# A change to a kernel

A Trainium2 kernel in raw Bass. Each change is traced through the code before it is run; then its result is given, and at the end why.

## The inputs

From the reference program:

~~~python
D_MODEL = 1024
BATCH = 1
SEQ = 512
DEPTH = 1
DEC_BATCH = 8
DEC_SEQ = 8
PAST_LEN = 1024
PAGE_SIZE = 128
N_META = 16
HA = 4
DQK = 64
DVA = 128
HB = 4
DKB = 128
DVB = 128
CONV_W = 4
CHUNK = 64
QA_W = HA * 2 * DQK
KA_W = HA * 2 * DQK
VA_W = HA * DVA
CONV_DIM = HB * DKB * 2 + HB * DVB
Z_W = HB * DVB
PROJ_W = QA_W + KA_W + VA_W + CONV_DIM + Z_W + 2 * HB
MIX_W = HA * DVA + HB * DVB
HP = 8
NK = 128
N_EXPERTS = NK * NK
DPK = 256
PEER_TOPK = 16
PEER_BLOCK = 128
Q_BLOCK = 128
EPS = 1e-6
kernel_name = 'hymba_diffattn_gdn_peer_step'
_drawn_inputs = setup_inputs
def setup_inputs(seed: int = 0) -> dict:
    key = jax.random.key(seed)
    ks = jax.random.split(key, 32)
    f32 = jnp.float32
    def nrm(k, shape, s):
        return jax.random.normal(k, shape, f32) * s
    n_pages = PAST_LEN // PAGE_SIZE
    n_used = DEC_BATCH * n_pages
    n_pool = n_used + (n_used + 3) // 4
    page_table = jax.random.permutation(ks[6], n_pool)[:n_used].reshape(DEC_BATCH, n_pages).astype(jnp.int32)
    a_log = jnp.log(jax.random.uniform(ks[16], (DEPTH, HB), f32, 1.0, 16.0))
    dt = jnp.exp(jax.random.uniform(ks[17], (DEPTH, HB), f32, math.log(1e-3), math.log(1e-1)))
    dt_bias = dt + jnp.log(-jnp.expm1(-dt))
    return {
        'x_prompt': nrm(ks[0], (BATCH, SEQ, D_MODEL), 1.0),
        'x_sample': nrm(ks[1], (DEC_BATCH, DEC_SEQ, D_MODEL), 1.0),
        'cache_k': nrm(ks[2], (DEPTH, n_pool, PAGE_SIZE, HA, 2 * DQK), 1.0),
        'cache_v': nrm(ks[3], (DEPTH, n_pool, PAGE_SIZE, HA, DVA), 1.0),
        'state_ssm': nrm(ks[4], (DEPTH, DEC_BATCH, HB, DVB, DKB), 0.1),
        'state_conv': nrm(ks[5], (DEPTH, DEC_BATCH, CONV_W - 1, CONV_DIM), 1.0),
        'page_table': page_table,
        'meta_tokens': nrm(ks[7], (N_META, D_MODEL), 1.0),
        'norm1': 1.0 + nrm(ks[8], (DEPTH, D_MODEL), 0.05),
        'w_in': nrm(ks[9], (DEPTH, D_MODEL, PROJ_W), D_MODEL ** -0.5),
        'conv_w': nrm(ks[10], (DEPTH, CONV_W, CONV_DIM), CONV_W ** -0.5),
        'q_norm': 1.0 + nrm(ks[11], (DEPTH, DQK), 0.05),
        'k_norm': 1.0 + nrm(ks[12], (DEPTH, DQK), 0.05),
        'lam_q1': nrm(ks[13], (DEPTH, DQK), 0.1),
        'lam_k1': nrm(ks[14], (DEPTH, DQK), 0.1),
        'lam_q2': nrm(ks[15], (DEPTH, DQK), 0.1),
        'lam_k2': nrm(ks[18], (DEPTH, DQK), 0.1),
        'attn_subln': 1.0 + nrm(ks[19], (DEPTH, DVA), 0.05),
        'a_log': a_log,
        'dt_bias': dt_bias,
        'gdn_norm': 1.0 + nrm(ks[20], (DEPTH, DVB), 0.05),
        'w_out': nrm(ks[21], (DEPTH, MIX_W, D_MODEL), MIX_W ** -0.5),
        'norm2': 1.0 + nrm(ks[22], (DEPTH, D_MODEL), 0.05),
        'peer_wq': nrm(ks[23], (DEPTH, D_MODEL, HP * DPK), D_MODEL ** -0.5),
        'peer_keys': nrm(ks[24], (DEPTH, HP, 2, NK, DPK // 2), (DPK // 2) ** -0.5),
        'peer_u': nrm(ks[25], (DEPTH, N_EXPERTS, D_MODEL), D_MODEL ** -0.5),
        'peer_v': nrm(ks[26], (DEPTH, N_EXPERTS, D_MODEL), 0.3),
    }
def setup_inputs(seed=0):
    import zlib
    import numpy as np
    out = dict(_drawn_inputs(seed))
    spreads = {}
    factors = {'lam_q2': 4.916}
    for name, (base, spread) in spreads.items():
        noise = np.random.default_rng([zlib.crc32(name.encode()), seed]).standard_normal(out[name].shape)
        drawn = base * np.exp(spread * noise) if base else spread * noise
        out[name] = __import__('jax').numpy.asarray(drawn.astype(out[name].dtype))
    for name, factor in factors.items():
        out[name] = (out[name] * factor).astype(out[name].dtype)
    return out
~~~

## The kernel

This version passes the check below. Parts that the changes do not touch are left out, as marked.

~~~python
from contextlib import ExitStack
import numpy as np
import concourse.bass as bass
from concourse import mybir
from concourse.alu_op_type import AluOpType as ALU
F32 = mybir.dt.float32
I32 = mybir.dt.int32
U32 = mybir.dt.uint32
ACT = mybir.ActivationFunctionType
AX = mybir.AxisListType
D = 1024
KC = D // 128
SEQ, META = 512, 16
NPOS = META + SEQ
DB, DS = 8, 8
NSAMP = DB * DS
PAST, PAGE = 1024, 128
NPG = PAST // PAGE
NH = 4
DQ = 64
HD = 128
HW = NH * HD
CONV_W = 4
CONV = 3 * HW
CHUNK = 64
PT = SEQ // 128
NT = PT + 1
MROW = NSAMP
LAST = NSAMP + META
TOK = PT * 128 + LAST
ROWS = [128] * PT + [LAST]
OUT_ROWS = [128] * PT + [NSAMP]
EPS = 1e-6
NEG = -1.0e30
HP, NK, TOPK = 8, 128, 16
SLOTS = HP * TOPK
SETS = 2 * HP
LAM_INIT = 0.8 - 0.6
SLOPES = [2.0 ** (-(8.0 / NH) * (h + 1)) for h in range(NH)]
QC, KCOL, VC, CC, ZC, BC = 0, HW, 2 * HW, 3 * HW, 3 * HW + CONV, 4 * HW + CONV
HOME = (1, 0, 2)
SECTIONS = [("conv", CC, HW), ("conv", CC + HW, HW), ("conv", CC + 2 * HW, HW),
            ("z", ZC, HW), ("v", VC, HW), ("k", KCOL, HW), ("q", QC, HW)]
NSEC = len(SECTIONS)
PRE_PROMPT = CONV_W - 1
PRE_SAMPLE = PRE_PROMPT + NPOS
PRE_STEP = DS + CONV_W - 1
PRE_ROWS = PRE_SAMPLE + DB * PRE_STEP
LEVELS = 6
LAST_LEVELS = 4
ORDER = [PT] + list(range(PT))
UNITS = [(g, t) for g in range(NSEC) for t in ORDER]
Z0, V0, K0 = 3 * NT, 4 * NT, 5 * NT
LATE = K0 + NT + 3
PIECES = 6
NPAIR = DB // 2
RING = 7
DIAGS = 4
WEIGH, SUM, USED = 0.4, 1.3, 1.5
ZONE = KC * HW + 4 * NK
FRONT = 12832
NEVER = 1.0e9
def tables():
    p = np.arange(128)[:, None]
    t = np.arange(128)[None, :]
    stay = {"ident": (p == t).astype(np.float32), "ident_twice": (p % NSAMP == np.arange(NSAMP)[None, :]).astype(np.float32),
            "iota": np.tile(np.arange(TOPK, dtype=np.float32)[None, :], (128, 1))}
    early = {}
    u = np.arange(META + SEQ)[None, :]
    dist = META + p - (u - (SEQ - 128))
    stay["distance"] = np.where(dist >= 0, -dist, NEG).astype(np.float32)
    r = np.arange(128)
    slope = np.array(SLOPES)[(r // 16) % NH][:, None]
    tok = (r % DS)[:, None]
    stay["bias_past"] = (-slope * np.abs(PAST + tok - np.arange(PAST)[None, :])).astype(np.float32)
    new = []
    for pair in range(DB // 2):
        seq = 2 * pair + (r // 64)[:, None]
        key = np.arange(NSAMP)[None, :]
        d = tok - key % DS
        new.append(np.where((key // DS == seq) & (d >= 0), -slope * d, NEG).astype(np.float32))
    stay["bias_new"] = np.concatenate(new, axis=1)
    col = np.arange(64)[None, :]
    rr = r[:, None]
    stay["fold"] = ((col // 32 == rr // 64) & ((col // 8) % NH == (rr // 16) % NH)
                    & (col % 8 == rr % 8)).astype(np.float32)
    tok32 = np.arange(32)[None, :]
    stay["pick"] = np.concatenate([(rr // 32 == tok32 // DS) & ((rr // DS) % NH == h) & (rr % DS == tok32 % DS) for h in range(NH)], axis=1).astype(np.float32)
    early["first"] = ((rr // 8) % 2 == 0).astype(np.float32)
    early["second"] = ((rr // 8) % 2 == 1).astype(np.float32)
    group_p = p // CHUNK
    group_l = np.where(p < NSAMP, p // DS, np.where(p < LAST, 100, 200 + p))
    for name, g, home in (("prompt", group_p, stay), ("last", group_l, early)):
        same = g == g.T
        home[f"upto_{name}"] = (same & (p <= t)).astype(np.float32)
        home[f"outside_{name}"] = np.where(same & (p <= t), 0.0, NEG).astype(np.float32)
        early[f"after_{name}"] = (same & (p > t)).astype(np.float32)
        for lv in range(LEVELS if name == "prompt" else LAST_LEVELS):
            size = 1 << lv
            m = same & (p // (2 * size) == t // (2 * size)) & (p % (2 * size) < size) & (t % (2 * size) >= size)
            home[f"level{lv}_{name}"] = m.astype(np.float32)
    early["ones"] = np.ones((128, 128), np.float32)
# ... lines 103 to 106 left out
def columns(table):
    out, at = {}, 0
    for name, a in table.items():
        out[name] = (at, a.shape[1])
        at += a.shape[1]
    return out, at
STAY, EARLY = tables()
STAY_AT, NSTAY = columns(STAY)
EARLY_AT, NEARLY = columns(EARLY)
class Count:
    def __init__(self, eng):
        self.eng, self.n = eng, {}
    def inc(self, ins, sem):
        ins.then_inc(sem, 1)
        self.n[sem.name] = self.n.get(sem.name, 0) + 1
        return self.n[sem.name]
    def done(self, ins, sem):
        self.eng.wait_ge(sem, self.inc(ins, sem))
class Stream:
    def __init__(self, steps):
        self.steps = steps
        self.due = next(steps, NEVER)
def advance(streams, until):
    while min(s.due for s in streams) <= until:
        s = min(streams, key=lambda s: s.due)
        s.due = next(s.steps, NEVER)
def early_at(k):
    return -5000.0 + k
def unit_len(n):
    return 6.9 if n < Z0 else 11.1 if n < LATE else 9.0
def unit_at(n):
    if n < Z0:
        return early_at(22 + 6.9 * n + (10 if n >= NT else 0))
    if n < LATE:
        return early_at(135 + 11.1 * (n - Z0))
    return -77 + 9.0 * (n - LATE)
def after(n, k):
    return unit_at(n) + unit_len(n) + k
def conv_at(m):
    return after(m, 13)
def gdn_at(u, k):
    if u < 2:
        return early_at(126 + 104 * u + 2.2 * k)
    return SLOTS * (u - 2) + 1 + 1.0 * k
def turn_at(u):
    n = K0 + u + (2 if u <= NT else 1 if u < 2 * NT - 1 else 0)
    return after(n, -0.05 if u in (NT + 1, 2 * NT - 1) else -0.1)
def gdn_out_at(u, k):
    return gdn_at(u, (37 if u == 0 else 36) + k)
def past_at(p, k):
    return SLOTS * (PT - 1) + 2 + 15 * p + 0.85 * k
def att_at(n, k):
    return SLOTS * (n - 1) + (50 + 1.1 * k if n < PT else 64 + 0.7 * (k - 16))
def route_at(n, k):
    return SLOTS * (n - 1) + (74 if n < PT else 66) + 1.05 * k
def choose_at(n, pair, k):
    return SLOTS * (n - 1) + (101 if n < PT else 108) + 14 * pair + k
def hybrid_step(nc: bass.Bass, i, o, stay_table, early_table):
    ctx = ExitStack()
    with ctx:
        def keep(name, shape, dt=F32):
            return ctx.enter_context(nc.sbuf_tensor("sb_" + name, shape, dt))
        def stage(names):
            out = {}
            with ExitStack() as s:
                for name, (shape, dt) in names.items():
                    out[name] = s.enter_context(nc.sbuf_tensor("sb_" + name, shape, dt))
            return out
        def sem(name):
            return nc.alloc_semaphore(name)
        stay = keep("stay", [128, NSTAY])
        minus_half = keep("minus_half", [128, 16])
        kT = keep("kT", [128, NH, TOK])
        vtok = keep("vtok", [128, NT, HW])
        vmeta = keep("vmeta", [META, HW])
        qS = keep("qS", [128, NH, NSAMP])
        qt = keep("qt", [128, NH, 128])
        ga = keep("ga", [128, HD])
        lam = keep("lam", [128, 4])
        sgn = keep("sgn", [128, 2])
        hres = keep("hres", [128, 2, D])
        obl = keep("obl", [NSAMP, HW])
        ST = keep("ST", [128, 2, NH, HD])
        kqv = keep("kqv", [128, 3, NH, HD])
        zg = keep("zg", [128, HW])
        g_all = keep("g_all", [128, NT, NH])
        beta_all = keep("beta_all", [128, NT, NH])
        bG = keep("bG", [128, NT, NH])
        nG = keep("nG", [128, 112])
        eG = keep("eG", [128, 112])
        oss, oms, ors = (keep(name, [128, NH]) for name in ("oss", "oms", "ors"))
        def st(name, rows=128, width=None):
            at, w = STAY_AT[name]
            return stay[0:rows, at:at + (width or w)]
        V = [128, NH, HD]
        B = stage({
            "kb": (V, F32), "qg": (V, F32), "vb": (V, F32), "kd": (V, F32), "kbg": (V, F32), "knT": (V, F32), "kqT": ([128, NH, 2, 128], F32),
            "wq": ([128, 2, NH, 128], F32), "DT": (V, F32), "APT": ([128, NH, 2, 128], F32), "MT": ([128, 2, NH, HD], F32), "X": (V, F32), "XT": (V, F32),
            "Y": (V, F32), "U": (V, F32), "dl": (V, F32),
        })
        R = stage({"zone": ([128, 2, ZONE], F32), "rT": ([128, KC, 128], F32)})
        keep("room", [128, 2 * ZONE + KC * 128])
        F = stage({
            "early": ([128, NEARLY], F32), "xin": ([128, 2, D], F32), "xn": ([128, 2, D], F32), "sS": ([128, NH, DB, HD], F32), "oT": ([128, 2, NH, NSAMP], F32),
            "cs": ([128, 3, HW], F32), "bss": ([128, 8], F32), "bms": ([128, 8], F32), "brs": ([128, 8], F32),
            "ss": ([128, NT], F32), "ms": ([128, NT], F32), "rstd": ([128, NT], F32),
            "ba": ([128, NT, 2 * NH], F32), "ta": ([128, NT, NH], F32), "tb": ([128, NT, NH], F32), "tc": ([128, NT, NH], F32),
            "dtb": ([128, NH], F32), "nega": ([128, NH], F32), "gw": ([NSAMP, DB, NH], F32), "lam4": ([128, 4, DQ], F32),
        })
        G = stage({
            "xn2": ([128, 2, D], F32), "q2T": ([128, 2, 4, 128], F32), "gain2": ([128, D], F32),
            "score": ([128, 4, 4, NK], F32),
            "S": ([128, 2, PAST + NSAMP], F32), "wT": ([128, 2, SEQ], F32), "wTm": ([META, 2, 128], F32),
            "fold": ([128, 64], F32), "dm": ([128, 1], F32), "dZ": ([128, 1], F32),
            "nm": ([128, 2, 2], F32), "Z": ([128, 2, 2], F32), "rz": ([128, 2, 2], F32),
            "ass": ([128, NH], F32), "ams": ([128, NH], F32), "ars": ([128, NH], F32), "pages": ([1, DB * NPG], I32),
            "ss2": ([128, NT], F32), "ms2": ([128, NT], F32), "rstd2": ([128, NT], F32),
            "eidx": ([128, 2, SLOTS], U32), "best": ([128, 2 * TOPK], F32), "gate": ([128, 2, SLOTS], F32),
            "gmax": ([128, 2, TOPK], F32), "gsum": ([128, 2], F32),
            "top": ([128, 4, TOPK], F32), "tix": ([128, 4, TOPK], U32), "tixf": ([128, 4, TOPK], F32),
            "cand": ([128, 2, TOPK * TOPK], F32), "cix": ([128, 2, TOPK], U32), "cab": ([128, 2, 2, TOPK], U32),
            "cabf": ([128, 2, 2, TOPK], F32), "oh": ([128, 4 * TOPK, TOPK], F32),
            "h": ([128, 8], F32), "gel": ([128, 8], F32), "ew": ([128, 8], F32), "diag": ([128, DIAGS, 128], F32),
        })
        keep("front", [128, FRONT])
        F.update(stage({
            "xnT": ([128, KC, TOK], F32), "w": ([128, PIECES, KC // 4, HW], F32), "wba": ([128, KC, 2 * NH], F32), "raw": ([128, 2, HW], F32), "qkn": ([128, 2, HW], F32),
            "qst": ([128, 2, HW], F32), "gain_q": ([128, DQ], F32), "gain_k": ([128, DQ], F32), "gn": ([128, HD], F32),
            "ss8": ([128, 2, 8], F32), "ms8": ([128, 2, 8], F32), "rstd8": ([128, 2, 8], F32),
        }))
        G.update(stage({"uv": ([128, RING, 2 * D], F32)}))
        baT = R["rT"][0:2 * NH, :, :].rearrange("p k r -> p (k r)")[:, 0:TOK]
        gain1 = F["cs"][:, 0:2, :].rearrange("p a n -> p (a n)")
        squares = F["qkn"][:, :, :].rearrange("p a n -> p (a n)")
        zrow = F["qst"][0:PRE_PROMPT, 0, :]
        xin = [F["xin"][:, 0, :], F["xin"][:, 1, :], hres[:, 0, :], hres[:, 1, :]]
        cv = [x.rearrange("p a (j n) -> p (a j) n", j=2) for x in (F["xin"][:, :, :], hres[:, :, :])]
        cw = F["xn"][:, :, :].rearrange("p a (j n) -> p (a j) n", j=2)
        sST = hres[:, 0, :].rearrange("p (b v) -> p b v", b=DB)
        kdw = hres[0:NSAMP, 1, :].rearrange("p (b k) -> p b k", b=DB)
        def ea(name, rows=128, width=None):
            at, w = EARLY_AT[name]
            return F["early"][0:rows, at:at + (width or w)]
        bank = [ctx.enter_context(nc.psum_tensor(f"bank{b}", [128, 512], F32)) for b in range(8)]
        pre = nc.dram_tensor("pre_conv", [PRE_ROWS, CONV], F32).ap()
        kqv_sp = nc.dram_tensor("kqv_spilled", [NT, 128, 3 * HW], F32).ap()
        z_sp = nc.dram_tensor("z_spilled", [NT, 128, HW], F32).ap()
        q_sp = nc.dram_tensor("q_spilled", [PT, 128, HW], F32).ap()
# ... lines 255 to 288 left out
        s_conv = sem("conv_steps")
# ... lines 290 to 295 left out
        s_bap = sem("small_columns_projected")
        s_bac = sem("small_columns_copied")
# ... lines 298 to 337 left out
        PAIR_BANKS = ((3, 4, 5), (6, 7, 2))
        samp_rows = pre[PRE_SAMPLE:, :].rearrange("(b r) c -> b r c", r=PRE_STEP)
        def levels(u):
            return LAST_LEVELS if u == 0 else LEVELS
        def applied(u):
            return 2 * (2 * (levels(u) - 1) - 1)
        def chunks(u):
            return [(MROW, META, 72)] if u == 0 else [(0, CHUNK, 32 + NH * (u - 1)), (CHUNK, CHUNK, 48 + NH * (u - 1))]
        def before(u, per):
            return sum(per(m) for m in range(u))
        def nchunk(u):
            return 1 if u == 0 else 2
        def gate_cols(u):
            return (64, 68) if u == 0 else (NH * (u - 1), 16 + NH * (u - 1))
        def token_cols(t):
            return [(0, 128, META + 128 * t)] if t < PT else [(0, NSAMP, NPOS), (MROW, META, 0)]
        def out_rows(t):
            return [(0, 128, True, META + 128 * t)] if t < PT else [(0, NSAMP, False, 0), (MROW, META, True, 0)]
        def pre_rows(t):
            if t < PT:
                r = PRE_PROMPT + META + 128 * t
                return [(0, 128, pre[r:r + 128, :])]
            return [(0, NSAMP, samp_rows[:, CONV_W - 1:, :]), (MROW, META, pre[PRE_PROMPT:PRE_PROMPT + META, :])]
        def raw_count(n):
            return sum(2 if m % NT == 0 and m < 3 * NT else 1 for m in range(n % 2, n + 1, 2))
        def conv_loads(m):
            return sum(CONV_W if k % NT else 2 * CONV_W for k in range(m % 2, m + 1, 2))
        def spill_count(m):
            return sum(k % NT > 0 for k in range(m % 3, m + 1, 3))
        def kst_count(n):
            return sum(2 if m == 0 else 1 for m in range(n % 2, n + 1, 2))
# ... lines 369 to 378 left out
        def entry_bank(kind, n):
            e = entry_of[kind, n]
            return e % 2, e // 2
# ... lines 382 to 388 left out
        def weights_half(part):
            return R["zone"][:, part % 2, 0:KC * HW].rearrange("p (k n) -> p k n", k=KC)
        def keys_half(part):
            return R["zone"][:, part % 2, KC * HW:ZONE].rearrange("p (s n) -> p s n", s=4)
        def cache_quarter(q):
            at = (q % 2) * 4 * HW
            return R["zone"][:, q // 2, at:at + 4 * HW].rearrange("p (g n) -> p g n", g=4)
# ... lines 396 to 435 left out
        s_gtd = sem("gate_steps")
        s_uv = [sem(f"expert_rows{j}") for j in range(RING)]
        s_h = sem("activations")
        s_dg = sem("slot_weight_steps")
# ... lines 440 to 443 left out
        def slots(t):
            return SLOTS if t < PT else SLOTS // 2
        def pairs(t):
            return slots(t) // (2 * TOPK)
        def pairs_before(t):
            return sum(pairs(m) for m in range(t))
        ALL = [(t, n) for t in range(NT) for n in range(slots(t))]
        def added_here(m):
            t, n = ALL[m]
            return t < PT and (n % 5 == 4 or t + 1 == PT and n % 5 == 1)
        def added_before(m):
            return sum(added_here(k) for k in range(m))
        def weight_steps(m):
            return 3 * m - added_before(m)
        with nc.Block() as block:
            @block.sync
            def _(sp):
                quarter_k = KC // 4 * HW
                def x_loads():
                    for n, t in enumerate(ORDER):
                        yield early_at((0, 0.2, 0.4, 0.5, 4)[n])
                        if n == 4:
                            sp.wait_ge(s_xn, 1)
                        if t < PT:
                            sp.dma_start(xin[n % 4], i["x_prompt"][0, 128 * t:128 * t + 128, :]).then_inc(s_x[n % 4], 16)
                        else:
                            sp.dma_start(xin[n % 4][0:NSAMP], i["x_sample"].rearrange("b s d -> (b s) d")).then_inc(s_x[n % 4], 16)
                            sp.dma_start(xin[n % 4][MROW:LAST], i["meta_tokens"]).then_inc(s_x[n % 4], 16)
                def tables_loads():
                    yield early_at(0.1)
                    sp.dma_start(st("ident"), stay_table[:, 0:128]).then_inc(s_ident, 16)
                    yield early_at(1.3)
                    sp.dma_start(stay[:, 128:], stay_table[:, 128:]).then_inc(s_tables, 16)
                    yield early_at(1.25)
                    sp.dma_start(F["wba"][:, :, :], i["w_ba"]).then_inc(s_tables, 16)
                    yield early_at(1.35)
                    sp.dma_start(F["early"][:, :], early_table).then_inc(s_tables, 16)
                    yield early_at(40)
                    for h in range(NH):
                        sp.dma_start(F["sS"][:, h, :, :], i["state_ssm"][0, :, h].rearrange("b v k -> v b k")).then_inc(s_sS, 16)
# ... lines 484 to 524 left out
                def spills(m):
                    yield conv_at(m) + (9.5 if m < 2 * NT else 4.7)
                    sec, n = divmod(m, NT)
                    if m < 2 * NT:
                        sp.wait_ge(s_nrm, m + 1)
                    else:
                        sp.wait_ge(s_cs, m + 1)
                    sp.dma_start(kqv_sp[ORDER[n]][:, HW * HOME[sec]:HW * HOME[sec] + HW], F["cs"][:, m % 3, :]).then_inc(s_spill[m % 3], 16)
                def conv_outputs():
                    yield conv_at(3 * NT - 1) + 10
                    sp.dma_start(o["conv_prompt"][0, 0], pre[PRE_PROMPT + NPOS - 3:PRE_PROMPT + NPOS, :]).then_inc(s_cvo, 16)
                    sp.dma_start(o["conv_sample"][0], samp_rows[:, DS:, :]).then_inc(s_cvo, 16)
                def z_store(n):
                    yield after(Z0 + n, 2)
                    rows, r = ROWS[ORDER[n]], (3 * NT + n) % 2
                    sp.wait_ge(s_zm, n + 1)
                    sp.dma_start(z_sp[ORDER[n]][0:rows, :], F["raw"][0:rows, r, :]).then_inc(s_raw[r], 16)
                def k_store(n):
                    yield after(K0 + n, 4)
                    sp.wait_ge(s_qkn, 2 * (n + 1))
                    for r, rows, prompt, first in out_rows(ORDER[n]):
                        dst = (o["k_prompt"][0, 0] if prompt else o["k_sample"][0].rearrange("b s h d -> (b s) h d")).rearrange("r h d -> r (h d)")
                        sp.dma_start(dst[first:first + rows, :], F["qkn"][r:r + rows, n % 2, :]).then_inc(s_kst[n % 2], 16)
                def q_spill(n):
                    yield turn_at(NT + n) + 2
                    b, k = entry_bank("turn", NT + n)
                    sp.wait_ge(s_bank[b], k + 1)
                    sp.dma_start(q_sp[ORDER[n]], F["qst"][:, n % 2, :]).then_inc(s_qst, 16)
# ... lines 553 to 570 left out
                def states_out():
                    for h in range(NH):
                        yield gdn_at(0, 37 + 2 * h)
                        sp.wait_ge(s_snd, 3 * (h + 1))
                        sp.dma_start(o["ssm_sample"][0, :, h].rearrange("b v k -> v b k"), F["sS"][:, h, :, :]).then_inc(s_sst, 16)
                    yield gdn_at(NT - 1, 45)
                    sp.wait_ge(s_fTc, 1)
                    sp.dma_start(o["ssm_prompt"][0, 0].rearrange("h v k -> v h k"), B["U"][:, :, :]).then_inc(s_sst, 16)
                def query_load(n):
                    yield max(att_at(n - 1, 15), turn_at(2 * NT - 1) + 2.5)
                    sp.wait_ge(s_sc, 2 * NH * n)
                    sp.wait_ge(s_qst, 16 * (PT - 1))
                    sp.dma_start(qt[:, :, :].rearrange("p h r -> p (h r)"), q_sp[n]).then_inc(s_qt, 16)
                def route_loads(n):
                    for part in range(6):
# ... lines 586 to 596 left out
                        if part < 2:
                            sp.dma_start(weights_half(part), i["w_mixer"][part].rearrange("p (k n) -> p k n", k=KC)).then_inc(s_wr[part % 2], 16)
                        else:
                            sp.dma_start(R["zone"][:, part % 2, :], i["w_route"][part - 2]).then_inc(s_wr[part % 2], 16)
                def residual_load(n):
                    yield route_at(n, -1)
                    if n < PT:
                        sp.wait_ge(s_wt, NH * (n + 1))
                        sp.dma_start(G["S"][:, 0, 0:D], i["x_prompt"][0, 128 * n:128 * n + 128, :]).then_inc(s_x2, 16)
                    else:
                        sp.wait_ge(s_dw, NPAIR)
                        for r in range(2):
                            sp.dma_start(G["S"][NSAMP * r:NSAMP * r + NSAMP, 0, 0:D], i["x_sample"].rearrange("b s d -> (b s) d")).then_inc(s_x2, 16)
                def page_table():
                    yield past_at(0, -8)
                    sp.dma_start(G["pages"][:, :], i["page_table"].rearrange("b g -> (b g)").rearrange("(a n) -> a n", a=1)).then_inc(s_pg, 16)
                    sp.wait_ge(s_pg, 16)
# ... lines 614 to 627 left out
                def store(t):
                    yield SLOTS * t + slots(t) + 2.6
                    sp.wait_ge(s_yo, 2 * (t + 1))
                    if t < PT:
                        sp.dma_start(o["y_prompt"][0, 128 * t:128 * t + 128, :], hres[:, t % 2, :]).then_inc(s_yst, 16)
                    else:
                        sp.dma_start(o["y_sample"].rearrange("b s d -> (b s) d"), hres[0:NSAMP, t % 2, :]).then_inc(s_yst, 16)
# ... lines 635 to 647 left out
            def _(pool):
# ... lines 649 to 663 left out
                def x_rstd(n):
                    yield early_at(6.5 + 3 * n)
                    t = ORDER[n]
                    rows = ROWS[t]
                    pool.wait_ge(s_ms, n + 1)
                    nc.gpsimd.tensor_tensor(F["rstd"][0:rows, t:t + 1], F["ms"][0:rows, t:t + 1], minus_half[0:rows, 0:1], ALU.pow).then_inc(s_rstd, 1)
                def conv_rstd(m):
                    yield conv_at(m) + 7
                    rows = ROWS[ORDER[m % NT]]
                    r = slice(NH * (m % 2), NH * (m % 2) + NH)
                    pool.wait_ge(s_bms, m + 1)
                    if m >= 2:
                        pool.wait_ge(s_nrm, m - 1)
                    nc.gpsimd.tensor_tensor(F["brs"][0:rows, r], F["bms"][0:rows, r], minus_half[0:rows, 0:NH], ALU.pow).then_inc(s_brs, 1)
                def z_gain(n):
                    yield after(Z0 + n, 1)
                    rows, r = ROWS[ORDER[n]], (3 * NT + n) % 2
                    pool.wait_ge(s_vecs, 192)
                    b, k = entry_bank("unit", Z0 + n)
                    pool.wait_ge(s_bank[b], k + 1)
                    z = F["raw"][0:rows, r, :].rearrange("p (h d) -> p h d", h=NH)
                    nc.gpsimd.tensor_tensor(z, z, F["gn"][0:rows, :].unsqueeze(1).broadcast_to([rows, NH, HD]), ALU.mult).then_inc(s_zm, 1)
                def qk_rstd(u):
                    yield after(K0 + u, 2)
                    rows = ROWS[ORDER[u % NT]]
                    pool.wait_ge(s_ms8, u + 1)
                    nc.gpsimd.tensor_tensor(F["rstd8"][0:rows, u % 2, :], F["ms8"][0:rows, u % 2, :], minus_half[0:rows, 0:8], ALU.pow).then_inc(s_rstd8, 1)
                def gdn_rstd(u):
                    yield gdn_out_at(u, 2.5)
                    rows = OUT_ROWS[ORDER[u]]
                    pool.wait_ge(s_oms, u + 1)
                    nc.gpsimd.tensor_tensor(ors[0:rows, :], oms[0:rows, :], minus_half[0:rows, 0:NH], ALU.pow).then_inc(s_ors, 1)
                def clear_queries():
                    yield past_at(0, -1)
                    pool.wait_ge(s_q2p, 4 * PT)
                    pool.memset(Qd, 0.0).then_inc(s_qd0, 1)
                def attention_rstd(n):
                    yield att_at(n, 17.5)
                    rows = OUT_ROWS[n]
                    pool.wait_ge(s_ams, n + 1)
                    nc.gpsimd.tensor_tensor(G["ars"][0:rows, :], G["ams"][0:rows, :], minus_half[0:rows, 0:NH], ALU.pow).then_inc(s_ars, 1)
                def residual_rstd(n):
                    yield route_at(n, 10.5)
                    pool.wait_ge(s_ms, NT + n + 1)
                    nc.gpsimd.tensor_tensor(G["rstd2"][:, n:n + 1], G["ms2"][:, n:n + 1], minus_half[:, 0:1], ALU.pow).then_inc(s_rstd, 1)
# ... lines 709 to 715 left out
                for m, (t, n) in enumerate(ALL):
                    advance(work, m - RING + USED)
                    if m == 0:
                        for s_last, total in second_done:
                            pool.wait_ge(s_last, total)
                    if n % (2 * TOPK) == 0:
                        pool.wait_ge(s_idx, pairs_before(t) + n // (2 * TOPK) + 1)
                    if m >= RING and added_here(m - RING):
                        pool.wait_ge(s_va, added_before(m - RING) + 1)
                    elif m >= RING:
                        pool.wait_ge(s_vd, m - RING + 1 - added_before(m - RING))
                    nc.gpsimd.indirect_dma_start(uv[:, m % RING, :], None, i["peer_uv"], bass.IndirectOffsetOnAxis(ap=eidx[:, t % 2, n:n + 1], axis=0)).then_inc(s_uv[m % RING], 16)
            @block.scalar
            def _(act):
# ... lines 730 to 852 left out
                def gdn(u):
# ... lines 854 to 875 left out
                    for h in range(NH):
                        ins = nc.scalar.activation(B["DT"][0:rows, h, 0:rows], bank[2][0:rows, h * rows:(h + 1) * rows], ACT.Exp, bias=nG[0:rows, gc + h:gc + h + 1])
                    ins.then_inc(s_DT, 1)
                    yield gdn_at(u, 2)
                    for n, dst in enumerate((B["knT"], B["kqT"][:, :, 0])):
                        act.wait_ge(s_tr, 4 * u + n + 1)
                        nc.scalar.activation(dst[:, :, 0:rows], bank[3 + n][:, 0:NH * rows].rearrange("p (h r) -> p h r", h=NH), ACT.Copy).then_inc(s_tca, 1)
# ... lines 883 to 893 left out
                    act.wait_ge(s_uw, u + 1)
                    nc.scalar.activation(B["wq"][:, 0, :, 0:rows], bank[4][:, 0:NH * rows].rearrange("p (h r) -> p h r", h=NH), ACT.Copy).then_inc(s_uwc, 1)
                    nc.scalar.activation(B["U"][0:rows, :, :], bank[3][0:rows, :].rearrange("p (h d) -> p h d", h=NH), ACT.Copy).then_inc(s_uwc, 1)
                    if u == 0:
# ... lines 898 to 921 left out
                def attention_head(n, h):
# ... lines 923 to 926 left out
                    for a in range(2):
                        S = G["S"][:, u % 2, a * NPOS:a * NPOS + META + nk]
# ... lines 929 to 935 left out
                def attention_squares(n):
                    yield att_at(n, 16)
                    rows = OUT_ROWS[n]
                    if n < PT:
                        act.wait_ge(s_pv, NH * (n + 1))
                    else:
                        act.wait_ge(s_dot, 1)
                    if n:
                        act.wait_ge(s_ams, n)
                    for h in range(NH):
                        cols = slice(h * HD, (h + 1) * HD)
                        nc.scalar.activation(xn2[0:rows, n % 2, cols], bank[6][0:rows, cols], ACT.Square, accum_out=G["ass"][0:rows, h:h + 1]).then_inc(s_ass, 1)
                def spread_queries(p):
                    yield past_at(p, 0)
                    act.wait_ge(s_qd0, 1)
                    if p:
                        act.wait_ge(s_ds, 4 * p)
                    for h in range(NH):
                        for a in range(2):
                            at = (2 * h + a) * DS
                            first = 2 * p * DS
                            nc.scalar.activation(Qd[64 * a:64 * a + 64, h, :, at:at + DS], qS[64 * a:64 * a + 64, h, first:first + 2 * DS].rearrange("p (b s) -> p b s", s=DS),
                                                 ACT.Copy).then_inc(s_qd, 1)
                def past_weights(p):
                    yield past_at(p, 8)
                    act.wait_ge(s_dadd, 4 * (p + 1))
                    S = G["S"][:, 0, :]
                    nc.scalar.activation(S, S, ACT.Exp, bias=G["dm"][:, :], accum_out=G["dZ"][:, :]).then_inc(s_de, 1)
                    yield past_at(p, 11)
                    act.wait_ge(s_dw, p + 1)
                    act.wait_ge(s_pv, NH * PT)
                    if p:
                        act.wait_ge(s_dpv, 4 * p)
                    nc.scalar.activation(G["wT"][:, 0, :], bank[5][:, :], ACT.Copy).then_inc(s_dwc, 1)
                    nc.scalar.activation(G["wT"][0:NSAMP, 1, 0:64], bank[6][0:NSAMP, 0:64], ACT.Copy).then_inc(s_dwc, 1)
                def past_out(p):
                    yield past_at(p, 16)
                    act.wait_ge(s_dpv, 4 * (p + 1))
                    r0 = 64 * (p % 2)
                    nc.scalar.activation(osamp[r0:r0 + 64, p // 2, :], bank[7][r0:r0 + 64, :], ACT.Copy).then_inc(s_doc, 1)
# ... lines 976 to 989 left out
                def residual_square(n):
                    yield route_at(n, 9)
                    act.wait_ge(s_h2, 2 * (n + 1))
                    act.wait_ge(s_ass, NH * (n + 1))
                    nc.scalar.activation(xn2[:, n % 2, :], hres[:, n % 2, :], ACT.Square, accum_out=G["ss2"][:, n:n + 1]).then_inc(s_ss, 1)
                def normed_copy(n):
                    yield route_at(n, 13)
                    act.wait_ge(s_yp, 2 * (n + 1))
                    for half in range(2):
                        act.wait_ge(s_xnT_ps, 2 * NT + 2 * n + half + 1)
                        nc.scalar.activation(R["rT"][:, 4 * half:4 * half + 4, :], bank[4 + half][:, :].rearrange("p (k r) -> p k r", k=4), ACT.Copy).then_inc(s_xnT, 1)
# ... lines 1001 to 1013 left out
                def gate_exp(n, pair):
                    yield choose_at(n, pair, 13)
                    j = pairs_before(n) + pair
                    act.wait_ge(s_gtd, 4 * j + 1)
                    nc.scalar.activation(G["gmax"][:, :, :], G["gmax"][:, :, :], ACT.Exp).then_inc(s_gt, 1)
# ... lines 1019 to 1045 left out
            def _(dve):
                count = Count(dve)
                def per_head(x, rows):
                    return x.unsqueeze(2).broadcast_to([rows, NH, HD])
# ... lines 1050 to 1136 left out
                def gdn(u):
# ... lines 1138 to 1143 left out
                    X, XT = B["X"][0:rows, :, 0:rows], B["XT"][0:rows, :, 0:rows]
                    def mask_level(lv):
                        nc.vector.tensor_tensor(B["MT"][0:rows, lv % 2, :, 0:rows], B["APT"][0:rows, :, 0, 0:rows], level(lv), ALU.mult).then_inc(s_mt, 1)
                    yield gdn_at(u, 0)
                    if u:
# ... lines 1149 to 1155 left out
                    beta = per_head(beta_all[0:rows, t, :], rows)
                    nc.vector.tensor_tensor(B["kb"][0:rows], kn, beta, ALU.mult).then_inc(s_vec, 1)
                    nc.vector.tensor_tensor(B["qg"][0:rows], qn, per_head(eG[0:rows, gc:gc + NH], rows), ALU.mult).then_inc(s_vec, 1)
                    nc.vector.tensor_tensor(B["vb"][0:rows], vn, beta, ALU.mult).then_inc(s_vec, 1)
                    yield gdn_at(u, 2)
                    for n, dst in enumerate((B["kqT"][:, :, 1], B["wq"][:, 1])):
                        dve.wait_ge(s_tr, 4 * u + 3 + n)
                        nc.vector.tensor_copy(dst[:, :, 0:rows], bank[5 + n][:, 0:NH * rows].rearrange("p (h r) -> p h r", h=NH)).then_inc(s_tcd, 1)
# ... lines 1164 to 1166 left out
                    for half in range(2):
                        ps = bank[(2, 7)[half]][0:rows, :].rearrange("p (h a r) -> p h a r", h=2, a=2)[:, :, :, 0:rows]
                        count.inc(nc.vector.tensor_tensor(B["APT"][0:rows, 2 * half:2 * half + 2, :, 0:rows], ps,
                                                          B["DT"][0:rows, 2 * half:2 * half + 2, 0:rows].unsqueeze(2).broadcast_to([rows, 2, 2, rows]), ALU.mult), s_at)
                    yield gdn_at(u, 5)
                    dve.wait_ge(s_at, 2 * (u + 1))
                    count.done(nc.vector.tensor_tensor(B["MT"][0:rows, 0, :, 0:rows], B["APT"][0:rows, :, 0, 0:rows], level(0), ALU.mult), s_x0)
                    count.inc(nc.vector.tensor_tensor(XT, st("ident", rows, rows).unsqueeze(1).broadcast_to([rows, NH, rows]), B["MT"][0:rows, 0, :, 0:rows], ALU.subtract), s_x0)
                    yield gdn_at(u, 6)
                    mask_level(1)
                    for lv in range(1, L):
# ... lines 1178 to 1183 left out
                        for pair in range(2):
                            _, b_x, b_xt = PAIR_BANKS[pair]
                            dve.wait_ge(s_xp, 2 * (M0 + lv - 1) + pair + 1)
                            for x, b in ((X, b_x), (XT, b_xt)):
                                if lv + 1 < L or x is XT:
                                    part = x[:, 2 * pair:2 * pair + 2]
                                    nc.vector.tensor_tensor(part, part, bank[b][0:rows, 0:2 * rows].rearrange("p (h r) -> p h r", h=2), ALU.subtract).then_inc(s_xx, 1)
                    kU = 8 + 4 * (L - 1)
                    n_chunk = before(u, nchunk)
                    if u == 0:
                        yield gdn_at(u, 33)
                        dve.wait_ge(s_uwc, 2)
                        dve.wait_ge(s_pa, 1)
                        nc.vector.tensor_tensor(B["dl"][0:NSAMP, :, :], B["U"][0:NSAMP, :, :], bank[5][0:NSAMP, :].rearrange("p (h d) -> p h d", h=NH), ALU.subtract).then_inc(s_dl, 1)
                    for n, (r0, size, e0) in enumerate(chunks(u)):
                        yield gdn_at(u, 35 if u == 0 else kU + 3 + 4 * n)
                        dve.wait_ge(s_uwc, 2 * (u + 1))
                        dve.wait_ge(s_pa, 2 * u + n + 1 + (u == 0))
                        nc.vector.tensor_tensor(B["dl"][r0:r0 + size, :, :], B["U"][r0:r0 + size, :, :],
                                                bank[5][r0:r0 + size, :].rearrange("p (h d) -> p h d", h=NH), ALU.subtract).then_inc(s_dl, 1)
                        yield gdn_at(u, 37 if u == 0 else kU + 5 + 4 * n)
# ... lines 1205 to 1240 left out
                def attention_head(n, h):
                    u = NH * n + h
                    nk = 128 * (n + 1)
                    S = G["S"][:, u % 2, 0:2 * NPOS].rearrange("p (a k) -> p a k", a=2)[:, :, 0:META + nk]
# ... lines 1245 to 1277 left out
                def past_bias(p):
                    S = G["S"][:, 0, :]
# ... lines 1280 to 1304 left out
                        nc.vector.tensor_tensor(hres[:, n % 2, cols], bank[6 + half][:, :], G["S"][:, 0, cols], ALU.add).then_inc(s_h2, 1)
# ... lines 1306 to 1378 left out
                def add_rows(m):
                    yield m + SUM - 0.1
                    t, n = ALL[m]
                    dve.wait_ge(s_dg, weight_steps(m) + 2)
                    nc.vector.scalar_tensor_tensor(hres[:, t % 2, :], uv[:, m % RING, D:2 * D], G["ew"][:, m % 8:m % 8 + 1], hres[:, t % 2, :], ALU.mult, ALU.add).then_inc(s_va, 1)
                def output(t):
                    yield SLOTS * t + slots(t) + SUM - 0.3
                    rows = OUT_ROWS[t]
                    dve.wait_ge(s_vd, SLOTS * t + slots(t) - added_before(SLOTS * t + slots(t)))
                    dve.wait_ge(s_va, added_before(SLOTS * t + slots(t)))
                    for half in range(2):
                        cols = slice(512 * half, 512 * half + 512)
                        nc.vector.tensor_tensor(hres[0:rows, t % 2, cols], bank[half][0:rows, :], hres[0:rows, t % 2, cols], ALU.add).then_inc(s_yo, 1)
# ... lines 1392 to 1400 left out
                for m, (t, n) in enumerate(ALL):
                    advance(work, m)
                    dve.wait_ge(s_uv[m % RING], 16 * (m // RING + 1))
                    nc.vector.tensor_tensor_reduce(out=uv[:, m % RING, 0:D], in0=uv[:, m % RING, 0:D], in1=xn2[:, t % 2, :], scale=1.0, scalar=0.0,
                                                   op0=ALU.mult, op1=ALU.add, accum_out=G["h"][:, m % 8:m % 8 + 1]).then_inc(s_h, 1)
                advance(work, NEVER - 1)
            @block.tensor
            def _(pe):
# ... lines 1409 to 1421 left out
                def unit(n):
# ... lines 1423 to 1425 left out
                    for part in range(4):
# ... lines 1427 to 1434 left out
                        for kk in (2 * part, 2 * part + 1):
                            ins = nc.tensor.matmul(bank[b][0:rows, :], lhsT=F["xnT"][:, kk, 128 * t:128 * t + rows], rhs=F["w"][:, piece % PIECES, kk % 2, :], start=kk == 0, stop=kk == KC - 1)
                        ins.then_inc(s_proj, 1)
                def small_columns():
                    yield early_at(56.6)
                    pe.wait_ge(s_tables, 48)
                    pe.wait_ge(s_xnT, 2 * NT)
                    for kk in range(KC):
                        nc.tensor.matmul(bank[2][0:2 * NH, :], lhsT=F["wba"][:, kk, :], rhs=F["xnT"][:, kk, 0:SEQ], start=kk == 0, stop=kk == KC - 1)
                        ins = nc.tensor.matmul(bank[3][0:2 * NH, 0:LAST], lhsT=F["wba"][:, kk, :], rhs=F["xnT"][:, kk, SEQ:TOK], start=kk == 0, stop=kk == KC - 1)
                    ins.then_inc(s_bap, 1)
                    yield early_at(60)
# ... lines 1447 to 1451 left out
                def turn(u):
                    rows = ROWS[ORDER[u % NT]]
                    b, k = entry_bank("turn", u)
                    yield turn_at(u)
                    pe.wait_ge(s_qkn, 2 * (u + 1))
                    pe.wait_ge(s_bank[b], k)
                    for h in range(NH):
                        ins = nc.tensor.transpose(bank[b][:, h * rows:(h + 1) * rows], F["qkn"][0:rows, u % 2, h * HD:(h + 1) * HD], st("ident", rows, rows))
                    ins.then_inc(s_qkT_ps, 1)
# ... lines 1461 to 1476 left out
                def gdn(u):
# ... lines 1478 to 1499 left out
                    if u:
                        pe.wait_ge(s_kqv, 16 * u)
                    for n, (src, need) in enumerate(((kqv[:, 0], 0), (B["kb"], 1), (kqv[:, 1], 0), (B["qg"], 2))):
                        if u == 0:
                            pe.wait_ge(s_nrm, NT + 1)
# ... lines 1505 to 1516 left out
                    for h in range(NH):
                        at = (h % 2) * 256
                        ps = bank[(2, 7)[h // 2]][0:rows, at:at + 256].rearrange("p (a r) -> p a r", a=2)[:, :, 0:rows]
                        ins = nc.tensor.matmul(ps, lhsT=B["knT"][:, h, 0:rows], rhs=B["kqT"][:, h, :, 0:rows], start=True, stop=True)
                    ins.then_inc(s_kk, 1)
                    yield gdn_at(u, 6)
                    pe.wait_ge(s_x0, 2 * (u + 1))
                    for h in range(NH):
                        ins = nc.tensor.transpose(bank[3][0:rows, h * rows:(h + 1) * rows], B["XT"][0:rows, h, 0:rows], ident)
                    ins.then_inc(s_xtr, 1)
                    for lv in range(1, L):
# ... lines 1528 to 1531 left out
                        for pair in range(2):
# ... lines 1533 to 1537 left out
                            for n in range(2):
                                h = 2 * pair + n
                                ins = nc.tensor.matmul(bank[PAIR_BANKS[pair][0]][0:rows, n * rows:(n + 1) * rows], lhsT=B["MT"][0:rows, lv % 2, h, 0:rows], rhs=B["X"][0:rows, h, 0:rows], start=True, stop=True)
                            ins.then_inc(s_y, 1)
                        yield gdn_at(u, k + 2)
                        for pair in range(2):
                            _, b_x, b_xt = PAIR_BANKS[pair]
                            pe.wait_ge(s_yc, 2 * m + pair + 1)
                            if lv + 1 < L:
                                for n in range(2):
                                    h = 2 * pair + n
                                    nc.tensor.matmul(bank[b_x][0:rows, n * rows:(n + 1) * rows], lhsT=B["XT"][0:rows, h, 0:rows], rhs=B["Y"][0:rows, h, 0:rows], start=True, stop=True)
                            for n in range(2):
                                h = 2 * pair + n
                                ins = nc.tensor.matmul(bank[b_xt][0:rows, n * rows:(n + 1) * rows], lhsT=B["Y"][0:rows, h, 0:rows], rhs=B["XT"][0:rows, h, 0:rows], start=True, stop=True)
                            ins.then_inc(s_xp, 1)
                    kU = 8 + 4 * (L - 1)
# ... lines 1555 to 1557 left out
                    for h in range(NH):
                        nc.tensor.matmul(bank[3][0:rows, h * HD:(h + 1) * HD], lhsT=B["XT"][0:rows, h, 0:rows], rhs=B["vb"][0:rows, h, :], start=True, stop=True)
                    for h in range(NH):
                        ins = nc.tensor.matmul(bank[4][:, h * rows:(h + 1) * rows], lhsT=B["kbg"][0:rows, h, :], rhs=B["XT"][0:rows, h, 0:rows], start=True, stop=True)
                    ins.then_inc(s_uw, 1)
                    if u == 0:
                        for h in range(NH):
# ... lines 1565 to 1575 left out
                            for n in range(DB):
                                ps = bank[4][:, :].rearrange("p (a h r) -> p a h r", a=2, h=NH)[:, :, h, n * DS:(n + 1) * DS]
                                ins = nc.tensor.matmul(ps, lhsT=sST[:, n, :], rhs=B["wq"][:, :, h, n * DS:(n + 1) * DS], start=True, stop=True)
                            ins.then_inc(s_oT, 1)
                        yield gdn_at(u, 32)
# ... lines 1581 to 1586 left out
                        for h in range(NH):
                            ps = bank[7][0:NSAMP, h * HD:(h + 1) * HD]
                            nc.tensor.matmul(ps, lhsT=F["oT"][:, 1, h, :], rhs=st("ident"), start=True, stop=False)
                            ins = nc.tensor.matmul(ps, lhsT=B["APT"][0:NSAMP, h, 1, 0:NSAMP], rhs=B["dl"][0:NSAMP, h, :], start=False, stop=True)
                        ins.then_inc(s_po, 1)
                    for n, (r0, size, _) in enumerate(chunks(u)):
# ... lines 1593 to 1599 left out
                        for h in range(NH):
                            ins = nc.tensor.matmul(bank[5][r0:r0 + size, h * HD:(h + 1) * HD], lhsT=B["wq"][:, 0, h, r0:r0 + size], rhs=old[:, h, :], start=True, stop=True)
                        ins.then_inc(s_pa, 1)
                        yield gdn_at(u, 36 if u == 0 else kU + 4 + 4 * n)
                        pe.wait_ge(s_dl, 2 * u + n + 1 + (u == 0))
                        for h in range(NH):
                            ins = nc.tensor.matmul(bank[6][:, h * HD:(h + 1) * HD], lhsT=B["kd"][r0:r0 + size, h, :], rhs=B["dl"][r0:r0 + size, h, :], start=True, stop=True)
                        ins.then_inc(s_pst, 1)
                        for h in range(NH):
                            ps = bank[7][r0:r0 + size, h * HD:(h + 1) * HD]
                            nc.tensor.matmul(ps, lhsT=B["wq"][:, 1, h, r0:r0 + size], rhs=old[:, h, :], start=True, stop=False)
                            ins = nc.tensor.matmul(ps, lhsT=B["APT"][r0:r0 + size, h, 1, r0:r0 + size], rhs=B["dl"][r0:r0 + size, h, :], start=False, stop=True)
                        ins.then_inc(s_po, 1)
                    if u + 1 == NT:
# ... lines 1614 to 1618 left out
                def sample_updates(h):
                    yield gdn_at(0, 35.5 + 2 * h)
                    pe.wait_ge(s_kdw, h + 1)
                    if h:
                        pe.wait_ge(s_snd, 3 * h)
                    for half in range(2):
                        ins = nc.tensor.matmul(bank[3 + half][:, :], lhsT=B["dl"][0:NSAMP, h, :], rhs=kdw[:, 4 * half:4 * half + 4, :].rearrange("p b k -> p (b k)"), start=True, stop=True)
                    ins.then_inc(s_sn, 1)
                def attention_head(n, h):
# ... lines 1628 to 1689 left out
                        nc.tensor.matmul(bank[5][:, 64 * g:64 * g + 64], lhsT=G["S"][:, 0, g * PAGE:(g + 1) * PAGE], rhs=G["fold"][:, :], start=True, stop=True)
                    nc.tensor.matmul(bank[6][0:NSAMP, 0:64], lhsT=G["S"][:, 0, PAST:], rhs=G["fold"][:, :], start=True, stop=True).then_inc(s_dw, 1)
# ... lines 1692 to 1737 left out
                def normed(n):
                    yield route_at(n, 12)
                    pe.wait_ge(s_xn, NT + n + 1)
                    for half in range(2):
                        for k in range(4):
                            kk = 4 * half + k
                            ins = nc.tensor.transpose(bank[4 + half][:, k * 128:(k + 1) * 128], xn2[:, n % 2, kk * 128:(kk + 1) * 128], st("ident"))
                        ins.then_inc(s_xnT_ps, 1)
# ... lines 1746 to 1790 left out
INPUTS = ["x_prompt", "x_sample", "state_ssm", "state_conv", "page_table", "meta_tokens", "norm1", "w_in",
          "conv_w", "q_norm", "k_norm", "lam_q1", "lam_k1", "lam_q2", "lam_k2", "attn_subln", "a_log", "dt_bias", "gdn_norm", "norm2"]
OUTPUTS = {"y_prompt": (1, SEQ, D), "y_sample": (DB, DS, D), "k_prompt": (1, 1, NPOS, NH, HD), "v_prompt": (1, 1, NPOS, NH, HD),
           "k_sample": (1, DB, DS, NH, HD), "v_sample": (1, DB, DS, NH, HD), "ssm_prompt": (1, 1, NH, HD, HD),
           "ssm_sample": (1, DB, NH, HD, HD), "conv_prompt": (1, 1, CONV_W - 1, CONV), "conv_sample": (1, DB, CONV_W - 1, CONV)}
def route_layout(w):
    k, n = w.shape[0] // 128, w.shape[1] // HW
    return w.reshape(k, 128, n, HW).transpose(2, 1, 0, 3).reshape(n, 128, k * HW)
def kernel(**inputs):
# ... lines 1800 to 1813 left out
    for name, a in given.items():
        a = np.ascontiguousarray(a)
        arrays["in_" + name] = a
        i[name] = nc.dram_tensor("in_" + name, a.shape, mybir.dt.from_np(a.dtype), kind="ExternalInput").ap()
    o = {name: nc.dram_tensor("out_" + name, shape, F32, kind="ExternalOutput").ap() for name, shape in OUTPUTS.items()}
# ... lines 1819 to 1824 left out
~~~

## The check

Each version is built for the chip and then run in the instruction-level simulator with its race detector on. The run must end, and the outputs must be finite and agree with the reference within bounds. A version can fail by a data race, a semaphore race, a deadlock, NaN or inf, wrong values, a read of memory that it has not written, or a refusal by the build. The simulator fills memory that was never written with NaN and refuses most reads of bytes that still belong to an earlier tile.

## Change 1, to the kernel above

~~~diff
--- before.py
+++ after.py
@@ -54,7 +54,7 @@
 LATE = K0 + NT + 3
 PIECES = 6
 NPAIR = DB // 2
-RING = 7
+RING = 8
 DIAGS = 4
 WEIGH, SUM, USED = 0.4, 1.3, 1.5
 ZONE = KC * HW + 4 * NK
@@ -201,11 +201,11 @@
         V = [128, NH, HD]
         B = stage({
             "kb": (V, F32), "qg": (V, F32), "vb": (V, F32), "kd": (V, F32), "kbg": (V, F32), "knT": (V, F32), "kqT": ([128, NH, 2, 128], F32),
-            "wq": ([128, 2, NH, 128], F32), "DT": (V, F32), "APT": ([128, NH, 2, 128], F32), "MT": ([128, 2, NH, HD], F32), "X": (V, F32), "XT": (V, F32),
-            "Y": (V, F32), "U": (V, F32), "dl": (V, F32),
+            "wq": ([128, 2, NH, 128], F32), "DT": (V, F32), "APT": ([128, NH, 2, 128], F32),
         })
+        B.update(X=B["kb"], XT=B["qg"], U=B["knT"], Y=B["DT"], dl=B["vb"], MT=B["kqT"].rearrange("p (a h) b r -> p a (h b) r", a=2))
         R = stage({"zone": ([128, 2, ZONE], F32), "rT": ([128, KC, 128], F32)})
-        keep("room", [128, 2 * ZONE + KC * 128])
+        keep("room", [128, 52 * 128])
         F = stage({
             "early": ([128, NEARLY], F32), "xin": ([128, 2, D], F32), "xn": ([128, 2, D], F32), "sS": ([128, NH, DB, HD], F32), "oT": ([128, 2, NH, NSAMP], F32),
             "cs": ([128, 3, HW], F32), "bss": ([128, 8], F32), "bms": ([128, 8], F32), "brs": ([128, 8], F32),
~~~

### Trace

1. The hunks in order.
   - `RING = 8`: touches `uv`, `s_uv`, and the `m % RING`, `m - RING` and `m // RING` indices.
   - `B = stage({...})` loses `MT`, `X`, `XT`, `Y`, `U`, `dl`.
   - `B.update(...)` makes these names views of `kb`, `qg`, `DT`, `knT`, `vb` and a rearranged `kqT`.
   - `keep("room", ...)` falls from `2 * ZONE + KC * 128` columns to `52 * 128`.

2. Ring. Gather m=8 lands in slot 0 and waits for the consumption of row m-8=0 through `s_va` or `s_vd`. The reader waits for `16 * (m // RING + 1)`, which is 32 for m=8 and 16 for m=7 in slot 7. `s_uv` is built by `range(RING)`, so eight semaphores exist. `h` and `ew` are indexed `m % 8`, independently of the ring. Nothing disagrees here.

3. Do the aliases clobber live data inside a unit?
   - `X` on `kb` and `XT` on `qg`: the transposes of both finish at `s_tr` counts that ACT and DVE await before the mask work. Closed.
   - `MT` on `kqT`: its first write follows `dve.wait_ge(s_at, 2 * (u + 1))`. The APT products read banks 2 and 7, which the `s_kk` matmuls fill, and those are the last readers of `knT` and `kqT`. The wait for `s_kk` itself is in left-out lines.
   - `Y` on `DT`: `DT` is last read by the same APT products, before `s_x0`, on which PE waits ahead of the level matmuls.
   - `U` on `knT`: it is written after `act.wait_ge(s_uw, u + 1)`, and matmuls complete in order, as the Trainium skill's TensorE page states.
   - `dl` on `vb`: `vb` is read by the matmuls that end in `s_uw`, and `dl` is written after `s_uwc`.

4. Across units, `vb` of u+1 overwrites `dl` of u, which PE reads up to `s_po`. DVE reaches `s_po` through the norm of the unit's output, and gdn_out is left out. This stays open and is not relied on.

5. Is the new `room` large enough for everything beneath it? `stage` opens its own `ExitStack` and returns after it closes, so its tensors are released. `B` is therefore laid at a base address, then `R` at the same base, and `keep("room")` holds that range before `F` and `G` are laid behind it.
   - Old `B`, in units of 128 columns: six V at 4 make 24, `kqT` 8, `wq` 8, `DT` 4, `APT` 8, `MT` 8, five V 20. That is 80 units, or 10240 columns.
   - `R`: ZONE = 8·512 + 4·128 = 4608, so 2·4608 + 8·128 = 10240 columns. Old `room` was exactly 10240.
   - New `B`: 24 + 8 + 8 + 4 + 8 = 52 units, or 6656 columns. `R` is unchanged at 10240.
   The new `room` covers `B` but not `R`. The last 3584 columns of `R` (14336 bytes per partition) now lie in `F` and `G`.

6. What lies there? `rT` is at `R` columns 9216 to 10240, which is 2560 to 3584 past the start of `F` and `G`.
   - In `G`: `xn2` takes 0–2048, `q2T` 2048–3072, `gain2` 3072–4096. `rT` covers half of `q2T` and the first 512 columns of `gain2`. `weights_half(1)` starts at 4608 and runs to 8704, so past 6656 it covers all of `xn2`.
   - In `F`: the printed `early` tables come to 2 + 9·128 = 1154 columns (tables is partly left out). With the tables left out of the print (392 columns more), `xin` then takes about 1550–3600 and `xn` about 3600–5650.

7. Are these overlaps live together? `baT` is `rT` on 8 partitions over 592 columns, so 2560–3152, inside `xin` and nearly all of it in `xin[:, 1, :]`. It belongs to the small-column projection at `early_at(56.6)` onward. `cv[0]` is a view of the same `xin`, and conv stages begin at `conv_at(0)` = early 22 + 6.9 + 13 = 41.9, recurring about every 7. The loads into `cv` are ordered against conv readers, while `baT` follows `s_bap`; no printed wait joins the two. Later, `route_loads` writes `weights_half(1)` by DMA over `xn2`, which `tensor_tensor_reduce` reads for every slot. The printed route and slot lines show no wait for that pairing, since the two were separate memory before. Completion order between this DMA on the sync queue and the vector engine needs a semaphore.

8. Space shrinks by 14336 bytes and `uv` grows by 8192, so the build has room. Wrong values would follow too (`gain2` overwritten by `rT`), but the unordered accesses are met first, during the early phase. The aliasing in step 3 appears sound; the undersized `room` is the decisive fault. The forecast is a data race.

Verdict before the run: it fails with a data race (chance of passing: 4 in 100).

### Result

The version failed with a data race.

~~~text
RaceCondition: Single-core race (core 0)
WRITE(sb_rT) without proper synchronization with prior op READ(sb_xin) which is DVE instruction #23, but this WRITE is only synchronized with DVE instructions through #19.
Prior Instruction I-9546 : DVE TensorTensor out=[dt.float32@sb_xin_set:[[2048, 128], [1, 1024]]] in=[dt.float32@sb_xin_set:[[2048, 128], [1, 1024]], dt.float32@sb_xin_set+1024:[[2048, 128], [1, 1024]]] op=AluOpType.add  update:S[conv_steps]++1
Current Instruction I-4814 : ACT Activation wait:S[small_columns_projected]>=1 out=[dt.float32@sb_rT_set:[[1024, 8], [1, 512]]] in=[dt.float32@bank2_set:[[512, 8], [1, 512]], 0, 1, 0] func=ActivationFunctionType.Copy  update:S[small_columns_copied]++1
~~~

## Why change 1 failed

Another version passed the same check. Against the failing version:

~~~diff
--- before.py
+++ after.py
@@ -54,7 +54,7 @@
 LATE = K0 + NT + 3
 PIECES = 6
 NPAIR = DB // 2
-RING = 8
+RING = 7
 DIAGS = 4
 WEIGH, SUM, USED = 0.4, 1.3, 1.5
 ZONE = KC * HW + 4 * NK
@@ -156,11 +156,11 @@
 def past_at(p, k):
     return SLOTS * (PT - 1) + 2 + 15 * p + 0.85 * k
 def att_at(n, k):
-    return SLOTS * (n - 1) + (50 + 1.1 * k if n < PT else 64 + 0.7 * (k - 16))
+    return SLOTS * (n - 1) + (50 + 0.8 * k if n < PT else 64 + 0.7 * (k - 16))
 def route_at(n, k):
-    return SLOTS * (n - 1) + (74 if n < PT else 66) + 1.05 * k
+    return SLOTS * (n - 1) + 66 + 1.05 * k
 def choose_at(n, pair, k):
-    return SLOTS * (n - 1) + (101 if n < PT else 108) + 14 * pair + k
+    return SLOTS * (n - 1) + (93 if n < PT else 108) + 14 * pair + k
 def hybrid_step(nc: bass.Bass, i, o, stay_table, early_table):
     ctx = ExitStack()
     with ctx:
@@ -201,11 +201,11 @@
         V = [128, NH, HD]
         B = stage({
             "kb": (V, F32), "qg": (V, F32), "vb": (V, F32), "kd": (V, F32), "kbg": (V, F32), "knT": (V, F32), "kqT": ([128, NH, 2, 128], F32),
-            "wq": ([128, 2, NH, 128], F32), "DT": (V, F32), "APT": ([128, NH, 2, 128], F32),
+            "wq": ([128, 2, NH, 128], F32), "DT": (V, F32), "APT": ([128, NH, 2, 128], F32), "MT": ([128, 2, NH, HD], F32), "X": (V, F32), "XT": (V, F32),
+            "Y": (V, F32), "U": (V, F32), "dl": (V, F32),
         })
-        B.update(X=B["kb"], XT=B["qg"], U=B["knT"], Y=B["DT"], dl=B["vb"], MT=B["kqT"].rearrange("p (a h) b r -> p a (h b) r", a=2))
         R = stage({"zone": ([128, 2, ZONE], F32), "rT": ([128, KC, 128], F32)})
-        keep("room", [128, 52 * 128])
+        keep("room", [128, 2 * ZONE + KC * 128])
         F = stage({
             "early": ([128, NEARLY], F32), "xin": ([128, 2, D], F32), "xn": ([128, 2, D], F32), "sS": ([128, NH, DB, HD], F32), "oT": ([128, 2, NH, NSAMP], F32),
             "cs": ([128, 3, HW], F32), "bss": ([128, 8], F32), "bms": ([128, 8], F32), "brs": ([128, 8], F32),
~~~

`stage` closes its `ExitStack` on return, so `R` is laid over the same columns as `B`, and only `keep("room", ...)` holds that range before `F` is laid down. `R` needs 2·4608 + 1024 = 10240 columns. The change cut `B` to 52·128 = 6656 columns and sized `room` to match `B`, leaving 3584 columns of `R` inside `F` and `G`.

`rT` occupies columns 9216–10240, that is 2560–3584 of `F`. With the left-out tables counted too, `early` has 1546 columns and `xin` spans about 1550–3600. `baT` is the first 592 columns of `rT`, so nearly all of it falls in `xin[:, 1, :]`. The reported DVE add of the convolution reads `sb_xin_set+1024`, that half. The reported ACT copy writes `sb_rT` after waiting for `small_columns_projected`, and it is ordered with DVE only through #19, not #23.

The repair's `keep("room", [128, 2 * ZONE + KC * 128])` cures this: the bytes become disjoint, as in the original kernel. Restoring the separate `B` tensors makes `B` 10240 columns again, but `room` alone separates `R` from `F`.

The deciding rule, that tensors whose contents are needed at the same time need disjoint bytes, and that two engines' conflicting accesses to shared bytes need an order such as a semaphore wait between them, comes from the allocation code and from the Trainium skill's overview, by which engines are unsynchronized. A chip could therefore corrupt convolution operands (not run).

The trace in hindsight. The forecast was right. Step 5 decided it: 52 units against the 80 that `R` needs. Steps 6 and 7 then named the very pair reported, `baT` against the `cv[0]` view of `xin`. Recounted, 10240, 6656, 3584 columns, 14336 bytes, 2560–3152 and 41.9 all hold. Step 4 is wrong on one point: for unit 0, PE reads `dl` past `s_po`, because the matmuls of `sample_updates` for heads 1 to 3, which end in `s_sn`, take `B["dl"]` as `lhsT` and are issued later; the verdict does not rest on it.

Step 6 relied on `tables`, partly left out; the message confirms that `rT` and `xin` overlap. The second overlap in step 7, `weights_half(1)` over `xn2`, follows from the arithmetic, but its missing wait rests on the partly left-out `route_loads` and is not run; the passing version has neither overlap. The `dl` on `vb` doubt in step 4 is not settled by this result, and the passing version gives `dl` its own tensor.

To carry over. When a reserved region covers several staged sets laid over one another, recompute the size of each set after shrinking one, and compare the reservation with the largest.
